# Rebalancing the gathered expert rows over the Vector, Scalar and Pool engines, with a two-bank PSUM work tile, batched gate multiplies and hi/lo splitting of nearly all late dense u tiles

A Trainium2 kernel in Tile, reviewed for correctness before it was run.

## The reference

~~~python
import jax
import jax.numpy as jnp
from jax import lax
import numpy as np
D_MODEL = 1024
BATCH = 1
SEQ = 512
DEPTH = 1
N_MEM = 256
BLOCK = 128
FOX_HEADS = 8
FOX_HD = 64
SWA_HEADS = 8
SWA_KV_HEADS = 2
SWA_HD = 64
WINDOW = 128
MEM_HEADS = 4
MEM_HD = 128
N_BRANCH = 3
PEER_HEADS = 8
N_KEYS = 128
N_EXPERTS = N_KEYS * N_KEYS
PEER_QD = 256
PEER_TOPK = 16
PEER_CHUNK = 128
EPS = 1e-6
NEG_INF = -1e30
FOX_W = FOX_HEADS * FOX_HD
SWA_W = SWA_HEADS * SWA_HD
SWA_KV_W = SWA_KV_HEADS * SWA_HD
MEM_W = MEM_HEADS * MEM_HD
IN_WIDTHS = (FOX_W, FOX_W, FOX_W, FOX_HEADS, SWA_W, SWA_KV_W, SWA_KV_W, MEM_W, N_BRANCH * D_MODEL)
IN_COLS = 3 * FOX_W + FOX_HEADS + SWA_W + 2 * SWA_KV_W + MEM_W + N_BRANCH * D_MODEL
kernel_name = 'hybrid_fox_swa_mem_peer_block'
def rmsnorm(x, g):
    xf = x.astype(jnp.float32)
    y = xf * lax.rsqrt(jnp.mean(xf * xf, axis=-1, keepdims=True) + EPS)
    return (y * g.astype(jnp.float32)).astype(x.dtype)
def head_rmsnorm(x, g):
    xf = x.astype(jnp.float32)
    return xf * lax.rsqrt(jnp.mean(xf * xf, axis=-1, keepdims=True) + EPS) * g.astype(jnp.float32)
def alibi_slopes(n):
    return 2.0 ** (-8.0 * (jnp.arange(n, dtype=jnp.float32) + 1.0) / n)
def fox_attention(q, k, v, log_f):
    B, S, H, d = q.shape
    nb = S // BLOCK
    c = jnp.cumsum(log_f, axis=1).transpose(0, 2, 1)
    q_blocks = q.reshape(B, nb, BLOCK, H, d).transpose(1, 0, 2, 3, 4)
    c_blocks = c.reshape(B, H, nb, BLOCK).transpose(2, 0, 1, 3)
    vf = v.astype(jnp.float32)
    kpos = jnp.arange(S)
    scale = d ** -0.5
    def one_block(args):
        i, q_i, c_i = args
        s = jnp.einsum('bqhd,bkhd->bhqk', q_i, k) * scale
        s = s + (c_i[..., :, None] - c[..., None, :])
        qpos = i * BLOCK + jnp.arange(BLOCK)
        s = jnp.where(kpos[None, :] <= qpos[:, None], s, NEG_INF)
        p = jax.nn.softmax(s, axis=-1)
        return jnp.einsum('bhqk,bkhd->bqhd', p, vf)
    o = lax.map(one_block, (jnp.arange(nb), q_blocks, c_blocks))
    return o.transpose(1, 0, 2, 3, 4).reshape(B, S, H, d)
def swa_attention(q, k, v, sinks, slopes):
    B, S, Hq, d = q.shape
    G = k.shape[2]
    R = Hq // G
    nb = S // BLOCK
    qb = q.reshape(B, nb, BLOCK, G, R, d)
    def band(t):
        t = t.astype(jnp.float32)
        tp = jnp.concatenate([jnp.zeros((B, BLOCK, G, d), jnp.float32), t], axis=1)
        tp = tp.reshape(B, nb + 1, BLOCK, G, d)
        return jnp.concatenate([tp[:, :-1], tp[:, 1:]], axis=2)
    kb = band(k)
    vb = band(v)
    s = jnp.einsum('bnqgrd,bnkgd->bngrqk', qb, kb) * d ** -0.5
    qi = jnp.arange(BLOCK)[:, None]
    kj = jnp.arange(2 * BLOCK)[None, :]
    dist_i = qi + BLOCK - kj
    in_window = (dist_i >= 0) & (dist_i < WINDOW)
    blk_ok = (jnp.arange(nb)[:, None] > 0) | (jnp.arange(2 * BLOCK)[None, :] >= BLOCK)
    mask = in_window[None] & blk_ok[:, None, :]
    s = s - slopes.astype(jnp.float32).reshape(G, R)[:, :, None, None] * dist_i.astype(jnp.float32)
    s = jnp.where(mask[None, :, None, None], s, NEG_INF)
    sink = jnp.broadcast_to(sinks.astype(jnp.float32).reshape(1, 1, G, R, 1, 1), s.shape[:-1] + (1,))
    p = jax.nn.softmax(jnp.concatenate([s, sink], axis=-1), axis=-1)[..., :-1]
    o = jnp.einsum('bngrqk,bnkgd->bnqgrd', p, vb)
    return o.reshape(B, S, Hq, d)
def memory_attention(q, k, v):
    d = q.shape[-1]
    s = jnp.einsum('bshd,bmhd->bhsm', q, k) * d ** -0.5
    p = jax.nn.softmax(s, axis=-1)
    return jnp.einsum('bhsm,bmhd->bshd', p, v.astype(jnp.float32))
def peer_ffn(h, w_q, keys1, keys2, u, v):
    B, S, D = h.shape
    half = PEER_QD // 2
    q = (h @ w_q).astype(jnp.float32).reshape(B, S, PEER_HEADS, 2, half)
    s1 = jnp.einsum('bshd,hkd->bshk', q[..., 0, :], keys1.astype(jnp.float32))
    s2 = jnp.einsum('bshd,hkd->bshk', q[..., 1, :], keys2.astype(jnp.float32))
    v1, i1 = lax.top_k(s1, PEER_TOPK)
    v2, i2 = lax.top_k(s2, PEER_TOPK)
    cand = (v1[..., :, None] + v2[..., None, :]).reshape(B, S, PEER_HEADS, PEER_TOPK * PEER_TOPK)
    sv, si = lax.top_k(cand, PEER_TOPK)
    e1 = jnp.take_along_axis(i1, si // PEER_TOPK, axis=-1)
    e2 = jnp.take_along_axis(i2, si % PEER_TOPK, axis=-1)
    experts = e1 * N_KEYS + e2
    gates = jax.nn.softmax(sv, axis=-1)
    n_act = PEER_HEADS * PEER_TOPK
    n_chunks = (B * S) // PEER_CHUNK
    hc = h.reshape(n_chunks, PEER_CHUNK, D)
    ec = experts.reshape(n_chunks, PEER_CHUNK, n_act)
    gc = gates.reshape(n_chunks, PEER_CHUNK, n_act)
    def chunk(args):
        h_c, e_c, g_c = args
        a = jnp.einsum('cd,ced->ce', h_c.astype(jnp.float32), u[e_c].astype(jnp.float32))
        act = jax.nn.gelu(a, approximate=False) * g_c
        return jnp.einsum('ce,ced->cd', act, v[e_c].astype(jnp.float32))
    out = lax.map(chunk, (hc, ec, gc))
    return out.reshape(B, S, D).astype(h.dtype)
def setup_inputs(seed: int = 0) -> dict:
    key = jax.random.key(seed)
    ks = jax.random.split(key, 25)
    L = DEPTH
    D = D_MODEL
    def nrm(k, shape, scale):
        return scale * jax.random.normal(k, shape, jnp.float32)
    return {
        'x': nrm(ks[0], (BATCH, SEQ, D), 1.0),
        'mem': nrm(ks[1], (BATCH, N_MEM, D), 1.0),
        'norm1_g': 1.0 + nrm(ks[2], (L, D), 0.02),
        'w_in': nrm(ks[3], (L, D, IN_COLS), D ** -0.5),
        'b_gate': nrm(ks[4], (L, N_BRANCH * D), 0.02),
        'b_forget': 2.0 + nrm(ks[5], (L, FOX_HEADS), 0.5),
        'fox_q_g': 1.0 + nrm(ks[6], (L, FOX_HD), 0.02),
        'fox_k_g': 1.0 + nrm(ks[7], (L, FOX_HD), 0.02),
        'swa_q_g': 1.0 + nrm(ks[8], (L, SWA_HD), 0.02),
        'swa_k_g': 1.0 + nrm(ks[9], (L, SWA_HD), 0.02),
        'swa_sinks': nrm(ks[10], (L, SWA_HEADS), 0.5),
        'mem_norm_g': 1.0 + nrm(ks[11], (L, D), 0.02),
        'w_mem_kv': nrm(ks[12], (L, D, 2 * MEM_W), D ** -0.5),
        'mem_q_g': 1.0 + nrm(ks[13], (L, MEM_HD), 0.02),
        'mem_k_g': 1.0 + nrm(ks[14], (L, MEM_HD), 0.02),
        'w_fox_o': nrm(ks[15], (L, FOX_W, D), FOX_W ** -0.5),
        'w_swa_o': nrm(ks[16], (L, SWA_W, D), SWA_W ** -0.5),
        'w_mem_o': nrm(ks[17], (L, MEM_W, D), MEM_W ** -0.5),
        'w_out': nrm(ks[18], (L, D, D), D ** -0.5),
        'norm2_g': 1.0 + nrm(ks[19], (L, D), 0.02),
        'w_peer_q': nrm(ks[20], (L, D, PEER_HEADS * PEER_QD), D ** -0.5),
        'peer_keys1': nrm(ks[21], (L, PEER_HEADS, N_KEYS, PEER_QD // 2), (PEER_QD // 2) ** -0.5),
        'peer_keys2': nrm(ks[22], (L, PEER_HEADS, N_KEYS, PEER_QD // 2), (PEER_QD // 2) ** -0.5),
        'peer_u': nrm(ks[23], (L, N_EXPERTS, D), D ** -0.5),
        'peer_v': nrm(ks[24], (L, N_EXPERTS, D), (PEER_HEADS * PEER_TOPK) ** -0.5),
    }
def reference(x, mem, norm1_g, w_in, b_gate, b_forget, fox_q_g, fox_k_g, swa_q_g, swa_k_g,
              swa_sinks, mem_norm_g, w_mem_kv, mem_q_g, mem_k_g, w_fox_o, w_swa_o, w_mem_o,
              w_out, norm2_g, w_peer_q, peer_keys1, peer_keys2, peer_u, peer_v):
    B, S, D = x.shape
    M = mem.shape[1]
    splits = [int(c) for c in np.cumsum(IN_WIDTHS)[:-1]]
    slopes = alibi_slopes(SWA_HEADS)
    for l in range(DEPTH):
        h = rmsnorm(x, norm1_g[l])
        z = h @ w_in[l]
        fq, fk, fv, ff, sq, sk, sv, mq, gl = jnp.split(z, splits, axis=-1)
        fq = head_rmsnorm(fq.reshape(B, S, FOX_HEADS, FOX_HD), fox_q_g[l])
        fk = head_rmsnorm(fk.reshape(B, S, FOX_HEADS, FOX_HD), fox_k_g[l])
        log_f = jax.nn.log_sigmoid((ff + b_forget[l]).astype(jnp.float32))
        o_fox = fox_attention(fq, fk, fv.reshape(B, S, FOX_HEADS, FOX_HD), log_f)
        o_fox = o_fox.reshape(B, S, FOX_W).astype(x.dtype)
        sq = head_rmsnorm(sq.reshape(B, S, SWA_HEADS, SWA_HD), swa_q_g[l])
        sk = head_rmsnorm(sk.reshape(B, S, SWA_KV_HEADS, SWA_HD), swa_k_g[l])
        o_swa = swa_attention(sq, sk, sv.reshape(B, S, SWA_KV_HEADS, SWA_HD), swa_sinks[l], slopes)
        o_swa = o_swa.reshape(B, S, SWA_W).astype(x.dtype)
        mn = rmsnorm(mem, mem_norm_g[l])
        mk, mv = jnp.split(mn @ w_mem_kv[l], 2, axis=-1)
        mk = head_rmsnorm(mk.reshape(B, M, MEM_HEADS, MEM_HD), mem_k_g[l])
        mq = head_rmsnorm(mq.reshape(B, S, MEM_HEADS, MEM_HD), mem_q_g[l])
        o_mem = memory_attention(mq, mk, mv.reshape(B, M, MEM_HEADS, MEM_HD))
        o_mem = o_mem.reshape(B, S, MEM_W).astype(x.dtype)
        gates = jax.nn.sigmoid((gl + b_gate[l]).astype(jnp.float32)).astype(x.dtype)
        gates = gates.reshape(B, S, N_BRANCH, D)
        merged = (gates[:, :, 0] * (o_fox @ w_fox_o[l])
                  + gates[:, :, 1] * (o_swa @ w_swa_o[l])
                  + gates[:, :, 2] * (o_mem @ w_mem_o[l]))
        x = x + merged @ w_out[l]
        x = x + peer_ffn(rmsnorm(x, norm2_g[l]), w_peer_q[l], peer_keys1[l], peer_keys2[l],
                         peer_u[l], peer_v[l])
    return x
_drawn_inputs = setup_inputs
def setup_inputs(seed=0):
    import zlib
    import numpy as np
    out = dict(_drawn_inputs(seed))
    spreads = {}
    factors = {'norm1_g': 6.286,
     'b_gate': 8.0,
     'fox_q_g': 8.0,
     'fox_k_g': 8.0,
     'swa_q_g': 8.0,
     'swa_k_g': 8.0,
     'swa_sinks': 105.589,
     'mem_norm_g': 8.0,
     'mem_q_g': 8.0,
     'mem_k_g': 8.0,
     'norm2_g': 47.834}
    for name, (base, spread) in spreads.items():
        noise = np.random.default_rng([zlib.crc32(name.encode()), seed]).standard_normal(out[name].shape)
        drawn = base * np.exp(spread * noise) if base else spread * noise
        out[name] = jnp.asarray(drawn.astype(out[name].dtype))
    for name, factor in factors.items():
        out[name] = (out[name] * factor).astype(out[name].dtype)
    return out
~~~

## The kernel before

This version passed the check below.

Parts that the change does not touch are left out, as marked.

~~~python
from contextlib import ExitStack
import concourse.bass as bass
import concourse.tile as tile
from concourse import mybir
from concourse._compat import with_exitstack
F32 = mybir.dt.float32
F32R = mybir.dt.float32r
BF16 = mybir.dt.bfloat16
I32 = mybir.dt.int32
U32 = mybir.dt.uint32
AF = mybir.ActivationFunctionType
OP = mybir.AluOpType
AX = mybir.AxisListType
S, D, NB, KC = 512, 1024, 4, 8
NMEM = 256
EPS = 1e-6
TOPK = 16
PH = 8
NK = 128
NJ = PH * TOPK
NC = 64
GROUPS = ((0,), (1, 2, 3))
BIG = 3
DENSE = (2, 3)
ND = len(DENSE)
TD = 128 * ND
FIRST_U, COVER, DURING, AFTER = 8, 24, 25, 0
PRE_U = 13
KEPT = FIRST_U + COVER
SPILT = (128 - KEPT) // 3
AMONG, UNWEIGHED = 1.0, 14
LAG = FIRST_U + COVER + DURING + AFTER
GA_LATE = 6
URING, URING_V = 6, 3
U_SPLIT = 2
VFAR = 3
PLAIN_ROWS, V_EARLY = 12, 5
GQ_PARTS = 2
RAW_MORE = 5
STEPS_U = 4
SPARE, STEPS_N = 4, 0.8
AHD = 3
GSPLIT = 4
GT = 4
TG = 32
GK = 4
WSLOT = 4 * 264
AHEAD, ROWS_IN, MORE = 4, 5, 2
LATER = 400
PACE = {"search": 20.0, "choose": 8.0, "rows": 3.5}
EARLY_ROWS, PER_ROW = 190, 4.6
@with_exitstack
def tile_block(ctx: ExitStack, tc: tile.TileContext, t: dict, out: bass.AP):
    nc = tc.nc
    V, A, PE, G = nc.vector, nc.scalar, nc.tensor, nc.gpsimd
    consts = ctx.enter_context(tc.tile_pool(name="consts", bufs=1))
    big = ctx.enter_context(tc.tile_pool(name="big", bufs=1))
    small = ctx.enter_context(tc.tile_pool(name="small", bufs=4))
    psum = ctx.enter_context(tc.tile_pool(name="psum", bufs=2, space=bass.MemoryType.PSUM))
    dram = ctx.enter_context(tc.tile_pool(name="dram", bufs=1, space=bass.MemoryType.DRAM))
    wp = ctx.enter_context(tc.tile_pool(name="wp", bufs=3))
    ep = ctx.enter_context(tc.tile_pool(name="ep", bufs=1, side="right"))
    BANKS = {"mm": 2, "tg": 1, "tp": 2, "sc": 2, "acc": 1}
    def bank(tag):
        return psum.tile([128, 512], F32, tag=tag, name=tag, bufs=BANKS[tag])
    side, credit, inside, pace = [iter(())], [0.0], [False], ["search"]
    def pump(part=1.0):
        if inside[0]:
            return
        inside[0] = True
        credit[0] += part * PACE[pace[0]]
        while credit[0] > 0:
            if pace[0] == "search":
                cost = next(side[0], None)
            else:
                with tc.high_priority(-LATER):
                    cost = next(side[0], None)
            if cost is None:
                credit[0] = 0.0
                break
            credit[0] -= cost
        inside[0] = False
    due, share = [0.0], [0.0]
    early, loads = [], [0]
    def load_raw(src, n):
        loads[0] += 1
        pool = early[0] if early and loads[0] % (RAW_MORE + 3) >= 3 else wp
        raw = pool.tile([128, WSLOT], F32, tag="raw", name="raw")
        fill(raw, src, n)
        return raw
    def fill(raw, src, n):
        if len(src.shape) == 3:
            nc.sync.dma_start(raw[:, :n].rearrange("p (c w) -> p c w", c=src.shape[0]), src.rearrange("c p w -> p c w"))
        else:
            nc.sync.dma_start(raw[:, :n], src)
    def load(src, n, w, fetch=None):
        pump()
        raw = (fetch or load_raw)(src, n * w)
        hi = wp.tile([128, WSLOT], F32R, tag="whi", name="whi")
        A.copy(hi[:, :n * w], raw[:, :n * w])
        return raw[:, :n * w], hi[:, :n * w], n, src.shape[0] if len(src.shape) == 3 else 1
    def rest(loaded, pool):
        raw, hi, n, c = loaded
        w = raw.shape[1]
        lo = wp.tile([128, WSLOT], F32R, tag="wlo", name="wlo")[:, :w]
        due[0] += pool
        if due[0] >= 1.0:
            due[0] -= 1.0
            G.tensor_tensor(lo, raw, hi.bitcast(F32), op=OP.subtract)
        else:
            V.tensor_sub(lo, raw, hi.bitcast(F32))
        if c > 1:
            return [x.rearrange("p (c n w) -> p n c w", c=c, n=n) for x in (hi, lo)]
        return [x.rearrange("p (n w) -> p n w", n=n) for x in (hi, lo)]
    def load_split(src, n, w, pool=None, fetch=None):
        return rest(load(src, n, w, fetch), share[0] if pool is None else pool)
    def split(hi, lo, src):
        A.copy(hi, src)
        V.tensor_sub(lo, src, hi.bitcast(F32))
    def mm3(ps, l, r, first=True, last=True):
        (lh, ll), (rh, rl) = l, r
        PE.matmul(ps, lh, rh, start=first, stop=False)
        PE.matmul(ps, lh, rl, start=False, stop=False)
        PE.matmul(ps, ll, rh, start=False, stop=last)
    def small_f(n, tag, bufs=None):
        return small.tile([128, n], F32, tag=tag, name=tag, **({"bufs": bufs} if bufs else {}))
    def wide(tag, nb, dt=F32):
        slot = big.tile([128, (1 if tag == "mg0" else BIG) * D], dt, tag=tag, name=tag)
# ... lines 129 to 131 left out
    def by_k(x):
        return x.rearrange("p (k s) -> p k s", k=KC)
    def chunks(x):
        return [x[:, k] for k in range(x.shape[1])]
    def pair(nb):
        return [by_k(wide(tag, nb, F32R)) for tag in ("hhi", "hlo")]
    xg = by_token(wide("mg0", 1))
    cst = consts.tile([128, 5, 128], F32, name="cst")
# ... lines 140 to 143 left out
    gcol = consts.tile([128, 46], F32, name="gcol")
# ... lines 145 to 147 left out
    eps = consts.tile([128, 24], F32, name="eps")
    V.memset(eps, EPS)
    mhalf = consts.tile([128, 24], F32, name="mhalf")
    V.memset(mhalf, -0.5)
    def rsqrt_mean(ss, n, size):
        v = small.tile([128, 24], F32, tag="rsv", name="rsv")[:, :n]
        y = small.tile([128, 24], F32, tag="rsy", name="rsy")[:, :n]
# ... lines 155 to 157 left out
    def squares(x, dst):
        junk = big.tile([128, D], BF16, tag="junk", name="junk")
        A.activation(junk[:, :x.shape[1]], x, AF.Square, accum_out=dst)
    def new_sums(parts):
        return small.tile([128, BIG, 4], F32, tag="sums", name="sums", bufs=2)[:, :, :parts]
# ... lines 163 to 166 left out
    def diagonals(r, nb):
        dg = small.tile([128, BIG, 128], F32, tag="dg", name="dg", bufs=1)
        for b in range(nb):
            A.activation(dg[:, b], ident, AF.Copy, scale=r[:, b:b + 1])
        return dg
    def turn(xs, g, hi, lo, dg=None, tags=("tp", "sc")):
        w = 128 * len(xs)
        for dc in range(KC):
# ... lines 175 to 182 left out
            if lo:
                V.scalar_tensor_tensor(lo[dc], ps[:, :w], g[:, dc:dc + 1], hi[dc].bitcast(F32),
                                       op0=OP.mult, op1=OP.subtract)
    def norm_t(xs, sums, g, hi, lo, tags=("tp", "sc")):
        turn(xs, g, hi, lo, diagonals(factors(sums, len(xs)), len(xs)), tags)
    xsum = new_sums(2)
# ... lines 189 to 193 left out
    pp = pre.enter_context(tc.tile_pool(name="pp", bufs=2))
    hT = [chunks(by_k(x)) for x in (ep.tile([128, D], F32R, tag="own", name="own"),
                                    pp.tile([128, D], F32R, name="ownlo", bufs=1))]
    norm_t([xg[:, 0]], xsum, g1, *hT)
    identb = consts.tile([128, 128], BF16, name="identb")
    V.tensor_copy(identb, ident)
    hb = consts.tile([128, 24], F32, name="hb")
    nc.sync.dma_start(hb, t["b_gate_cols"])
    hbh = consts.tile([128, 24], F32, name="hbh")
# ... lines 203 to 206 left out
    grow = consts.tile([128, 16], F32, name="grow")
# ... lines 208 to 210 left out
    causb = consts.tile([128, 128], BF16, name="causb")
    V.tensor_copy(causb, caus)
    nsink = consts.tile([128, 8], F32, name="nsink")
    V.tensor_scalar(nsink, sinks, -1.0, None, op0=OP.mult)
    distb = pp.tile([128, 256], BF16, name="distb", bufs=1)
    slope = pp.tile([128, 8, 128], BF16, name="slope", bufs=1)
    raw = wp.tile([128, WSLOT], F32, tag="raw", name="raw")
# ... lines 218 to 232 left out
    def gemm_plain(lhs, src, n, use, fetch):
# ... lines 234 to 244 left out
        use(0, ps)
    def halves(two):
        return two[:, :, :512], two[:, :, 512:]
    def gemm_tr(h, src):
# ... lines 249 to 253 left out
    def heads(lhs, src, nb, nh, hd, pad=0, n=None, also=None, fetch=None):
        z = pp.tile([128, BIG, 4 * 66], F32, tag="qn", name="qn")
        z = z[:, :nb, :nh * (hd + pad)].rearrange("p b (h d) -> p b h d", h=nh)
        ss = small_f(BIG * 4, "hss")[:, :nb * nh]
        def use(b, ps):
            A.copy(z[:, b, :, :hd], ps[:, :nh * hd].rearrange("p (h d) -> p h d", h=nh))
            sq = pp.tile([128, 256], F32, tag="sq", name="sq")[:, :nh * hd]
# ... lines 261 to 287 left out
    def p_t(p, tiles):
# ... lines 289 to 291 left out
        pT = pp.tile([128, 512], F32, tag="pT", name="pT")
        A.copy(pT[:, :tiles * 128], ps[:, :tiles * 128])
        return pT
    def new_p():
        return pp.tile([128, 512], F32, tag="p", name="p")
    def new_oT(g):
        return tuple(pp.tile([128, 4, BIG * 128], F32R, tag=n, name=n, bufs=1)[:, :, :128 * len(GROUPS[g])]
                     for n in ("ohi", "olo"))
    def finish(oT, po, den, nh, hd, i0, lb):
        w = nh * hd
        V.reciprocal(den, den)
        o = pp.tile([128, 512], F32, tag="o", name="o", bufs=1)
# ... lines 304 to 310 left out
    sv = pp.tile([128, NB, 128], F32, name="sv", bufs=1)
    skT = pp.tile([128, 1, S], F32, name="skT", bufs=1)
    xf = consts.tile([128, NB, 8], F32, name="xf")
    cum = consts.tile([128, NB, 8], F32, name="cum")
    def skvf(g, hT):
# ... lines 316 to 324 left out
        ab = small.tile([128, BIG, 8], F32, tag="ab", name="ab", bufs=2)[:, :nb]
# ... lines 326 to 335 left out
    def memory():
# ... lines 337 to 339 left out
        mT = [chunks(big.tile([128, BIG * D], F32R, tag=tag, name="mT")[:, :KC * NMEM].rearrange(
# ... lines 341 to 350 left out
    mkT = pp.tile([128, 4, NMEM], F32, name="mkT", bufs=1)
    mv = pp.tile([128, 2, 512], F32, name="mv", bufs=1)
    fkT, fv = {}, {}
    def new_q(g):
        return pp.tile([128, 4, BIG * 128], F32, tag="qT", name="qT", bufs=1)[:, :, :128 * len(GROUPS[g])]
    def fox_qkv(g, c, hT):
# ... lines 357 to 359 left out
        if g == 0:
            fkT[c] = pp.tile([128, 4, S], F32, tag="kT", name="kT")
            fv[c] = pp.tile([128, NB, 256], F32, tag="v", name="v")
# ... lines 363 to 457 left out
    def new_g(w):
        return pp.tile([128, BIG * 128], F32, tag="g", name="g", bufs=KC)[:, :w]
    def gates(g, i, hT, ccs=range(4)):
        gs = []
        for cc in ccs:
            c0 = 8 * i + 2 * cc
            if len(GROUPS[g]) == 1:
                bias = pp.tile([128, 256], F32, tag="sq", name="bias")
# ... lines 466 to 498 left out
    def mixers(g, hT):
# ... lines 500 to 523 left out
        mT = [by_k(ep.tile([128, D], F32, tag="own", name="own"))] if nb == 1 else pair(nb)
# ... lines 525 to 552 left out
    rstd = ep.tile([128, NB], F32, name="rstd")
    for b in (0, 1):
        eidx[b] = ep.tile([128, NJ], I32, name=f"eidx{b}")
        acts[b] = ep.tile([128, NJ], F32, name=f"acts{b}")
    gates_of = [ep.tile([128, len(bl), TOPK, PH], F32, name=f"gate{g}") for g, bl in enumerate(GROUPS)]
    for g, bl in enumerate(GROUPS):
        for i, b in enumerate(bl):
            gate[b] = gates_of[g][:, i].rearrange("p s h -> p (s h)")
            if b in DENSE:
                chosen[b] = [ep.tile([128, NJ], F32, name=f"e{i}_{b}") for i in (1, 2)]
    class Found:
        def __init__(self, pool, nb):
            self.ids = [pool.tile([128, nb, PH, TOPK], U32, name=f"ids{i}") for i in range(2)]
            self.best = pool.tile([128, nb, PH, TOPK], F32, name="best")
            self.pos = pool.tile([128, nb, PH, TOPK], U32, name="pos")
    ROWS = ((0, 1, 16, 0), (1, 3, 8, 16), (4, 4, 4, 40), (8, 8, 1, 56))
    def search(qq, h2T, f, nb, fetch=None):
        def top16(v, i, src, n):
            tmp = qq.tile([128, 128], F32, tag="tmp", name="tmp")
# ... lines 572 to 577 left out
        def candidates(v12):
            cand = qq.tile([128, nb, NC], F32, tag="cand", name="cand")
# ... lines 580 to 591 left out
        def scores(h):
            s = []
            keys = qq.tile([128, 2, NK], F32, tag="keys", name="keys")
            nc.sync.dma_start(keys, t["keysT"][:, 2 * h:2 * h + 2])
            qp = qq.tile([128, 2, 128 * nb], F32, tag="qp", name="qp")
# ... lines 597 to 607 left out
            for half in range(2):
# ... lines 609 to 612 left out
                sc = qq.tile([128, nb, NK], F32, tag="s", name="s", bufs=2 * (deep + 1))
# ... lines 614 to 618 left out
        for h in range(PH):
# ... lines 620 to 622 left out
            v12 = qq.tile([128, nb, 2, TOPK], F32, tag="v12", name="v12")
            for b in range(nb):
                for half in range(2):
                    top16(v12[:, b, half], f.ids[half][:, b, h], s[half][:, b], NK)
                    yield 1.6
            yield from top_pairs(h - 1)
            pairs[h] = candidates(v12)
        yield from top_pairs(PH - 1)
    def weigh(pool, f, g):
        nb = len(GROUPS[g])
        ex = pool.tile([128, nb, PH, TOPK], F32, name="ex")
        V.tensor_sub(ex, f.best, f.best[:, :, :, 0:1].to_broadcast([128, nb, PH, TOPK]))
        for b in range(nb):
            bf = ex[:, b].rearrange("p h s -> p (h s)")
            A.activation(bf, bf, AF.Exp, scale=rstd[:, GROUPS[g][b]:GROUPS[g][b] + 1])
        yield 0.4
        den = small.tile([128, BIG * PH], F32, tag="gden", name="gden", bufs=1)[:, :nb * PH]
# ... lines 640 to 646 left out
    def iota_of(pool):
        x = pool.tile([128, TOPK * NJ // 2], F32, name="iota_k")
        nc.sync.dma_start(x, t["c_iota_k"])
        return x.bitcast(BF16).rearrange("p (k s) -> p k s", k=TOPK)
    def choose(bp, f, lb, iota_k, dst):
        def new(tag, dt=F32):
            return bp.tile([128, PH, TOPK], dt, tag=tag, name=tag)
        sh, p3, p2, ri, rj = new("sh", U32), new("p3"), new("p2"), new("ri"), new("rj")
        V.tensor_scalar(sh, f.pos[:, lb], 3, None, op0=OP.logical_shift_right)
        V.tensor_scalar(p3, sh, -1.0, 0.0, op0=OP.add, op1=OP.max)
        V.tensor_scalar(sh, f.pos[:, lb], 2, None, op0=OP.logical_shift_right)
        V.tensor_copy(p2, f.pos[:, lb])
        yield 0.6
        V.scalar_tensor_tensor(p3, sh, -6.0, p3, op0=OP.add, op1=OP.max)
        V.scalar_tensor_tensor(ri, p2, -48.0, p3, op0=OP.add, op1=OP.max)
        yield 0.4
        V.tensor_scalar(rj, ri, 4.0, 24.0, op0=OP.mult, op1=OP.add)
        V.tensor_scalar(p3, ri, 8.0, 8.0, op0=OP.mult, op1=OP.add)
        V.scalar_tensor_tensor(rj, ri, 16.0, rj, op0=OP.mult, op1=OP.min)
        yield 0.6
        V.scalar_tensor_tensor(rj, ri, 48.0, rj, op0=OP.add, op1=OP.min)
        V.tensor_tensor(rj, rj, p3, op=OP.min)
        V.tensor_sub(rj, p2, rj)
        for i, r in enumerate((ri, rj)):
            yield 0.6
            rb = bp.tile([128, TOPK, PH], BF16, tag="rb", name="rb")
            V.tensor_copy(rb, r.rearrange("p h s -> p s h"))
            idb = bp.tile([128, TOPK, PH], BF16, tag="idb", name="idb")
            V.tensor_copy(idb, f.ids[i][:, lb].rearrange("p h k -> p k h"))
            hot = bp.tile([128, TOPK, TOPK, PH], BF16, tag="hot", name="hot")
            hv = hot.rearrange("p k s h -> p k (s h)")
            V.tensor_tensor(hv, rb.rearrange("p s h -> p (s h)")[:, None, :].to_broadcast([128, TOPK, NJ]),
                            iota_k, op=OP.is_equal)
            yield 1.6
            V.tensor_tensor(hot, hot, idb[:, :, None, :].to_broadcast([128, TOPK, TOPK, PH]), op=OP.mult)
            yield 1.4
            for n in (8, 4, 2):
# ... lines 684 to 686 left out
    def numbers_of(pool, f, lb, b, iota_k):
        g2r = pool.tile([128, D], F32, name="g2r")
        row = t["g2_row"]
        nc.sync.dma_start(g2r, bass.AP(tensor=row.tensor, offset=row.offset, ap=[[0, 128], [1, D]]))
        e = [pool.tile([128, NJ], F32, tag=f"e{i}", name=f"e{i}") for i in range(2)]
        yield from choose(pool, f, lb, iota_k, e)
        V.scalar_tensor_tensor(e[0], e[0], float(NK), e[1], op0=OP.mult, op1=OP.add)
        V.tensor_copy(eidx[b], e[0])
        if b == 0:
            h2n[0] = h2n[1] = ep.tile([128, D], F32, tag="own", name="own")
        V.scalar_tensor_tensor(h2n[b], x1[b], rstd[:, b:b + 1], g2r, op0=OP.mult, op1=OP.mult)
        yield 1.3
    JOBS = [(b, tab, j) for b in (0, 1) for tab in "uv" for j in range(NJ)]
    known, issued, done, ahead, flying, rpool = [2 * NJ], [0], [0], [AHEAD], {}, []
    def step(apart=False):
        while issued[0] < min(known[0], done[0] + ahead[0] + 1):
            n = issued[0]
            issued[0] += 1
            b, tab, j = JOBS[n]
            if ahead[0] > AHEAD and n % (ROWS_IN + MORE) >= ROWS_IN:
                r = wp.tile([128, WSLOT], F32, tag="raw", name="row")[:, :D]
            else:
                r = rpool[0].tile([128, D], F32, tag="row", name="row", bufs=ROWS_IN)
            G.indirect_dma_start(out=r, out_offset=None, in_=t["peer_" + tab],
                                 in_offset=bass.IndirectOffsetOnAxis(ap=eidx[b][:, j:j + 1], axis=0))
            flying[n] = r
        n = done[0]
        done[0] += 1
        b, tab, j = JOBS[n]
        r, c = flying.pop(n), slice(j, j + 1)
        if tab == "u":
            scr = big.tile([128, D], BF16, tag="junk", name="scr")
            tc.keep_in_program_order(
                V.scalar_tensor_tensor(scr, r, 1.0, h2n[b], op0=OP.mult, op1=OP.mult, accum_out=acts[b][:, c]))
            if j == NJ - 1:
                A.activation(acts[b], acts[b], AF.Gelu)
                V.tensor_mul(acts[b], acts[b], gate[b])
        elif apart:
            A.activation(r, r, AF.Copy, scale=acts[b][:, c])
            G.tensor_tensor(x1[b], x1[b], r, op=OP.add)
        else:
            tc.keep_in_program_order(
                V.scalar_tensor_tensor(x1[b], r, acts[b][:, c], x1[b], op0=OP.mult, op1=OP.add))
    def beside():
        kept = ExitStack()
        f = Found(kept.enter_context(tc.tile_pool(name="ia", bufs=1, side="right")), 1)
        with tc.tile_pool(name="qa", bufs=2, side="right") as qq:
            h2T = chunks(qq.tile([128, KC, 128], F32, name="aT", bufs=1))
            turn([x1[0]], g2, h2T, None)
            V.tensor_copy(rstd[:, 0:1], factors(sums, 1))
            yield 0.0
            lent, turns = by_token(wide("mg1", BIG)), [0]
            def fetch(src, n):
                i = turns[0] % (BIG + 1)
                turns[0] += 1
                raw = lent[:, i] if i < BIG else qq.tile([128, D], F32, tag="raw", name="raw", bufs=1)
# ... lines 743 to 747 left out
        with tc.tile_pool(name="ca", bufs=1, side="right") as pool:
# ... lines 749 to 752 left out
        pace[0], share[0] = "rows", 0.0
        credit[0] += 20.0
        rpool.append(ctx.enter_context(tc.tile_pool(name="rows", bufs=1, side="right")))
        while done[0] < EARLY_ROWS:
            step()
            yield 1.4
    later = []
    def get_x():
        xg, xsum = by_token(wide("mg1", BIG)), new_sums(1)
        for lb, b in enumerate(GROUPS[1]):
            nc.sync.dma_start(xg[:, lb], t["x"][b * 128:(b + 1) * 128])
            squares(xg[:, lb], xsum[:, lb])
        hT = [chunks(x) for x in pair(BIG)]
        norm_t([xg[:, b] for b in range(BIG)], xsum, g1, *hT)
        later.append(hT)
    with tc.tile_pool(name="ra", bufs=RAW_MORE, side="right") as ra:
        early.append(ra)
        xb, sums = mixers(0, hT)
        early.pop()
    x1[0] = xb[:, 0]
    hT, = later
    side[0] = beside()
    next(side[0])
    share[0] = 0.5
    xb, sums = mixers(1, hT)
    side[0] = iter(())
    for lb, b in enumerate(GROUPS[1]):
        x1[b] = xb[:, lb]
    pre.close()
    dp = ctx.enter_context(tc.tile_pool(name="dp", bufs=2))
    build = ExitStack()
    found = build.enter_context(tc.tile_pool(name="ib", bufs=1))
    gq, acc, late, v_raw, u_raw = {}, {}, [], {}, {}
    soon = dp.tile([128, LAG + 1 - GA_LATE, TD], F32, name="ga", bufs=1)
    def ga(k):
        s = k % (LAG + 1)
        return soon[:, s] if s <= LAG - GA_LATE else late[0][:, s - (LAG + 1 - GA_LATE)]
    def fetch_u(k):
        if k < PRE_U:
            u_raw[k] = soon[:, 4 * k:4 * k + 4].rearrange("p a b -> p (a b)")
            tc.keep_in_program_order(nc.sync.dma_start(u_raw[k], t["uT"][k]))
            return
        s = (k - PRE_U) % URING if k < LAG else (k - LAG + 1 + (LAG - 1 - PRE_U) % URING) % URING_V
        if s % BIG == 0:
            if k - PRE_U < URING:
                u_ring[s // BIG] = by_token(wide(("hhi", "hlo")[s // BIG], BIG))
        u_raw[k] = u_ring[s // BIG][:, s % BIG]
        if k > LAG + 2:
            tc.keep_in_program_order(nc.scalar.dma_start(u_raw[k], t["uT"][k]))
        else:
            nc.sync.dma_start(u_raw[k], t["uT"][k])
    u_ring, u_next = [None, None], [0]
    def fetch_u_to(k):
        while u_next[0] <= min(k, NK - 1):
            fetch_u(u_next[0])
            u_next[0] += 1
    def split_u(k):
        return k >= LAG and (k - LAG) % U_SPLIT > 0
    def dense_u(k):
        if k >= FIRST_U:
            fetch_u_to(min(max(k, PRE_U) + URING - 1, LAG) if k < LAG else k)
        w = u_raw.pop(k)
        if split_u(k):
            hi, lo = (gp[0].tile([128, D], F32R, tag=tag, name=tag, bufs=1) for tag in ("uhi", "ulo"))
            A.copy(hi, w)
            yield
            V.tensor_sub(lo, w, hi.bitcast(F32))
            yield
            ps, hi, lo = bank("mm"), *(x.rearrange("p (n w) -> p n w", n=KC) for x in (hi, lo))
            for dc in range(KC):
                mm3(ps[:, :TD], (hi[:, dc], lo[:, dc]), [x[dc] for x in h2s], dc == 0, dc == KC - 1)
            A.activation(ga(k), ps[:, :TD], AF.Gelu)
            return
        w = w.rearrange("p (n w) -> p n w", n=KC)
        yield
        ps = bank("mm")
        for dc in range(KC):
            PE.matmul(ps[:, :TD], w[:, dc], h2f[dc], start=dc == 0, stop=dc == KC - 1)
            yield
        A.activation(ga(k), ps[:, :TD], AF.Gelu)
    f = Found(found, BIG)
    h2T = [chunks(x) for x in pair(BIG)]
    h2f = chunks(dp.tile([128, KC, TD], F32, name="h2f", bufs=1))
    k_u, share[0] = 0, 0.0
    with tc.tile_pool(name="qb", bufs=2) as qq:
        turn([x1[b] for b in GROUPS[1]], g2, *h2T)
        spent, dg, credit[0] = 0.0, None, 0.0
        for cost in search(qq, h2T, f, BIG):
            spent += cost
            if dg is None and spent > 12.0:
                V.tensor_copy(rstd[:, 1:NB], factors(sums, BIG))
                dg = diagonals(rstd[:, 2:NB], ND)
                turn([x1[b] for b in DENSE], g2, h2f, None, dg)
            while u_next[0] < PRE_U and spent > 6.0 * u_next[0]:
                fetch_u_to(u_next[0])
            credit[0] += cost
            while credit[0] >= PER_ROW and NJ <= done[0] < known[0]:
                credit[0] -= PER_ROW
                with tc.high_priority(-LATER):
                    step(apart=True)
            if k_u < FIRST_U and spent > 104.0 / FIRST_U * (k_u + 1):
                list(dense_u(k_u))
                k_u += 1
    assert k_u == FIRST_U, (k_u, spent)
    cp = build.enter_context(tc.tile_pool(name="cp", bufs=1))
    ctx.enter_context(tc.manual_schedule(engines={mybir.EngineType.Pool, mybir.EngineType.DVE, mybir.EngineType.PE}))
    gd = [dram.tile([128, NK // GK, 128 // TG, GK * TG], F32, name=f"gd{i}") for i in range(ND)]
    slots, sides, stage = {}, {}, {}
    numbers = bank("tg")[:, :NK]
    V.tensor_copy(numbers, iota)
    iota_k = iota_of(cp)
    def turn_block(i):
        ps = bank("acc")
        b = DENSE[i]
        for k, src in enumerate((*chosen[b], gate[b])):
            PE.transpose(ps[:, k * 128:(k + 1) * 128], src, ident)
        eT = sp.tile([128, 3, 128], F32, tag="eT", name="eT", bufs=2)
        A.copy(eT.rearrange("p a b -> p (a b)"), ps[:, :384])
        slots[i] = eT
    def tokens(n):
        i, q = divmod(n, 128 // GT)
        return i, q * GT, slice(q * GT, (q + 1) * GT)
    def build_sides(n):
        i, _, ts = tokens(n)
        eT = slots[i]
        o = sp.tile([128, 2, GT, NK], F32, tag="o", name="o", bufs=AHD + 1)
        V.tensor_tensor(o, numbers[:, None, None, :].to_broadcast([128, 2, GT, NK]),
                        eT[:, :2, ts, None].to_broadcast([128, 2, GT, NK]), op=OP.is_equal)
        for u in range(GT):
            A.activation(o[:, 0, u], o[:, 0, u], AF.Copy, scale=eT[:, 2, ts.start + u:ts.start + u + 1])
        sides[n] = o
    def spread(n):
        i, t0, _ = tokens(n)
        o = sides.pop(n)
        if t0 % TG == 0:
            stage[0] = [wp.tile([128, WSLOT], F32, tag=tag, name="st")[:, :SPILT * TG].rearrange(
                "p (k t) -> p k t", t=TG) for tag in (("whi", "wlo") * 3)[n // (TG // GT) % 2 * 3:][:3]]
        ps = bank(("sc", "tp")[n % 2]).rearrange("p (t k) -> p t k", t=4)
        for u in range(GT):
            PE.matmul(ps[:, u], o[:, 1, u], o[:, 0, u], start=True, stop=True)
        c = t0 % TG
        kept = soon[:, :KEPT, i * 128 + t0:i * 128 + t0 + GT]
        V.tensor_mul(kept, ps[:, :, :KEPT].rearrange("p t k -> p k t"), kept)
        for hf in range(3):
            k0 = KEPT + hf * SPILT
            A.copy(stage[0][hf][:, :, c:c + GT], ps[:, :, k0:k0 + SPILT].rearrange("p t k -> p k t"))
        if c + GT == TG:
            for hf in range(3):
                k0 = KEPT + hf * SPILT
                nc.sync.dma_start(gd[i][:, k0 // GK:(k0 + SPILT) // GK, t0 // TG],
                                  stage[0][hf].rearrange("p (a k) t -> p a (k t)", k=GK))
    def get_gates(k, part):
        k -= k % GK
        if not KEPT <= k < NK or not 0 <= part < GQ_PARTS:
            return
        if part == 0:
            gq["raw"] = gp[0].tile([128, ND, 128 // TG, GK * TG], F32, tag="gq", name="gq")
            gq[k] = gq["raw"].rearrange("p i g (k t) -> p (i g) k t", k=GK)
        n = ND * (128 // TG) // GQ_PARTS
        i, g = divmod(part * n, 128 // TG)
        tc.keep_in_program_order(
            nc.sync.dma_start(gq["raw"][:, i, g:g + n].rearrange("p g k -> p (g k)"),
                              gd[i][:, k // GK, g:g + n].rearrange("p g k -> p (g k)")))
    def fetch_v(k):
        if k < NK:
            pool, n = (gp[0], 1) if k % SPARE == SPARE - 1 else (wp, None)
            tag = "last" if n else "raw"
            raw = pool.tile([128, D if n else WSLOT], F32, tag=tag, name=tag, **({"bufs": n} if n else {}))
            v_raw[k] = raw[:, :D]
            nc.sync.dma_start(v_raw[k], t["peer_v"][k * NK:(k + 1) * NK])
    def operands(k):
        fetch_v(k + VFAR)
        if k % GK == 0:
            for part in range(GQ_PARTS):
                get_gates(k + GK, part)
        raw, a = v_raw.pop(k), ga(k)
        if k >= KEPT:
            m = gq[k - k % GK][:, :, k % GK]
            g = a.rearrange("p (g t) -> p g t", t=TG)
            V.tensor_mul(g, m, g)
        ah = gp[0].tile([128, TD], F32R, tag="ah", name="ah")
        al = gp[0].tile([128, TD], F32R, tag="al", name="al")
        A.copy(ah, a)
        hi = wp.tile([128, WSLOT], F32R, tag="whi", name="whi")[:, :D]
        A.copy(hi, raw)
        yield
        w = [x[:, 0] for x in rest((raw, hi, 1, 1), 0.0)]
        V.tensor_sub(al, a, ah.bitcast(F32))
        yield w, ah, al
    def dense_v(k, w, ah, al):
        if k == 0:
            tags = ["tp", "tp", "sc", "sc"]
            for i in range(ND):
                for hf in range(2):
                    acc[i, hf] = bank(tags.pop())
        for i in range(ND):
            tok = slice(i * 128, i * 128 + 128)
            for hf in range(2):
                d = slice(hf * 512, hf * 512 + 512)
                mm3(acc[i, hf], (ah[:, tok], al[:, tok]), (w[0][:, d], w[1][:, d]), k == 0, k == NK - 1)
    NBAT = ND * 128 // GT
    PER = 128 // GT
    while k_u < FIRST_U + COVER:
        if k_u == FIRST_U + UNWEIGHED:
            list(weigh(cp, f, 1))
        list(dense_u(k_u))
        k_u += 1
    ahead[0] = AHEAD + MORE
    credit[0] = 0.0
    for job in (*(choose(cp, f, lb, iota_k, chosen[DENSE[lb - 1]]) for lb in (1, 2)), numbers_of(cp, f, 0, 1, iota_k)):
        for cost in job:
            credit[0] += cost
            while credit[0] >= AMONG and done[0] < known[0]:
                credit[0] -= AMONG
                step()
    known[0] = len(JOBS)
    build.close()
    lp = ctx.enter_context(tc.tile_pool(name="late", bufs=1))
    late.append(lp.tile([128, GA_LATE, TD], F32, name="late"))
    spreading = ExitStack()
    sp = spreading.enter_context(tc.tile_pool(name="sp", bufs=1))
    tile_u = None
    turn_block(0)
    for n in range(AHD):
        build_sides(n)
    credit[0] = 0.0
    for n in range(AHD, NBAT + AHD):
        if n < NBAT:
# ... lines 981 to 983 left out
        if n == NBAT - V_EARLY:
            for k in range(VFAR):
                fetch_v(k)
        credit[0] += STEPS_N
        while credit[0] >= 1.0 and done[0] < known[0]:
            credit[0] -= 1.0
            step()
        if (n + 4) % PER == 0 and n + 4 < NBAT:
            turn_block((n + 4) // PER)
        spread(n - AHD)
        for _ in range(STEPS_U):
            if tile_u is None and FIRST_U + COVER + n * DURING // NBAT >= k_u:
                tile_u = dense_u(k_u)
                next(tile_u)
                k_u += 1
            elif tile_u is not None and next(tile_u, 1):
                tile_u = None
    for _ in tile_u or ():
# ... lines 1002 to 1004 left out
    gp = [ctx.enter_context(tc.tile_pool(name="gp", bufs=2))]
    while k_u < LAG:
        list(dense_u(k_u))
        k_u += 1
    fetch_u_to(LAG + 2)
    start, ready = done[0], list(operands(0))[1]
    assert start >= 2 * NJ
    nc.sync.dma_start(out[0:128], x1[0])
    h2s = [x.rearrange("p (k t) -> p k t", t=TD) for x in (wide("hlo", BIG, F32R), wide("mg0", 1, F32R))]
    h2s = chunks(h2s[0][:, :KC]), chunks(h2s[0][:, KC:]) + chunks(h2s[1])
    for dc in range(KC):
        split(h2s[0][dc], h2s[1][dc], h2f[dc])
    begun = []
    for k in range(NK):
        now, coming, us = ready, operands(k + 1) if k + 1 < NK else None, begun
        if coming:
            next(coming)
        while done[0] < min(len(JOBS), start + (len(JOBS) - start) * (k + 1) // (NK - 4)):
            step()
        begun = []
        while k_u < min(NK, LAG + (NK - LAG) * (k + 1) // (NK - 5)):
            assert not begun and not (split_u(k_u) and any(split_u(n) for _, n in us))
            begun.append((dense_u(k_u), k_u))
            next(begun[-1][0])
            if split_u(k_u):
                next(begun[-1][0])
            k_u += 1
        ready = next(coming) if coming else None
        for u, n in us:
            list(u)
            fetch_u_to(n + URING_V)
        dense_v(k, *now)
    nc.sync.dma_start(out[128:256], x1[1])
    for i, b in enumerate(DENSE):
        for hf in range(2):
            d = slice(hf * 512, hf * 512 + 512)
            V.tensor_add(x1[b][:, d], x1[b][:, d], acc[i, hf])
            nc.sync.dma_start(out[b * 128:(b + 1) * 128, d], x1[b][:, d])
def _layout(i):
    import numpy as np
    i = {k: np.ascontiguousarray(v) for k, v in i.items()}
    f = np.float32
    def chunks(w, width):
        k, n = w.shape
        return np.ascontiguousarray(
            w.reshape(k // 128, 128, n // width, width).transpose(2, 1, 0, 3)).reshape(n // width, 128, -1)
    def halves(w, width):
        return np.stack([chunks(w[:512], width), chunks(w[512:], width)], axis=1)
    w = i["w_in"][0]
    order = [0, 4, 1, 5, 2, 6, 3, 7]
# ... lines 1055 to 1059 left out
    a = {
# ... lines 1061 to 1063 left out
        "w_skvf": halves(np.concatenate([skv, ff], axis=1), 264)[0],
        "w_tr": chunks(gl, 128),
        "w_o": np.concatenate([chunks(o, 256) for o in (i["w_fox_o"][0], wo_s, i["w_mem_o"][0])]),
        "w_out": halves(i["w_out"][0], 256),
        "w_mem": halves(i["w_mem_kv"][0], 256),
        "w_pq": chunks(i["w_peer_q"][0], 128),
        "keysT": np.stack([i["peer_keys1"][0], i["peer_keys2"][0]], axis=1).reshape(16, 128, 128).transpose(2, 0, 1),
        "peer_u": i["peer_u"][0],
# ... lines 1072 to 1077 left out
    def col(v, n):
        return np.concatenate([v] * n + [np.ones(128 - n * len(v), f)])[:, None]
    cols = [i[n][0].reshape(8, 128).T for n in ("norm1_g", "norm2_g", "mem_norm_g")]
    cols += [col(i[n][0], r) for n, r in (("fox_q_g", 1), ("fox_k_g", 1), ("swa_q_g", 2), ("swa_k_g", 2),
# ... lines 1082 to 1094 left out
    def words(v):
        half = (v.astype(f).view(np.uint32) >> 16).astype(np.uint16)
        return np.tile(half.view(f)[None], (128, 1))
    a["c_iota_k"] = words(np.repeat(np.arange(TOPK), NJ))
    a["c_iota_n"] = words(np.repeat(np.arange(NK), GT))
    return {k: np.ascontiguousarray(v) for k, v in a.items()}
def kernel(**inputs):
    import concourse.bacc as _bacc
    import concourse.tile as _tile
    from concourse.bass_utils import run_bass_kernel_spmd as _run
    nc = _bacc.Bacc("TRN2", target_bir_lowering=False, num_devices=1)
    arrays, aps = {}, {}
    for name, a in _layout(inputs).items():
        arrays[f"in_{name}_dram"] = a
        aps[name] = nc.dram_tensor(f"in_{name}_dram", a.shape, mybir.dt.from_np(a.dtype), kind="ExternalInput").ap()
    res = nc.dram_tensor("out_0_dram", (S, D), F32, kind="ExternalOutput").ap()
# ... lines 1111 to 1115 left out
~~~

## The change

The change takes load and SBUF port pressure off the Vector engine. The single-bank tags "tg" and "acc" become one two-bank PSUM tile. Once the mixers are done, that tile holds the running sum of the v rows or a copy of `h2n[1]` for the u rows. Some rows go to the Scalar and Pool engines instead, and the gate multiply handles up to four key rows in one instruction. Every dense u tile after `LAG` uses the three-product split form, with a second pair of split buffers in the slot that `h2f` leaves.

~~~diff
--- before.py
+++ after.py
@@ -31,15 +31,14 @@
 AMONG, UNWEIGHED = 1.0, 14
 LAG = FIRST_U + COVER + DURING + AFTER
 GA_LATE = 6
 URING, URING_V = 6, 3
-U_SPLIT = 2
 VFAR = 3
 PLAIN_ROWS, V_EARLY = 12, 5
 GQ_PARTS = 2
 RAW_MORE = 5
 STEPS_U = 4
-SPARE, STEPS_N = 4, 0.8
+SPARE, STEPS_N = 4, 0.95
 AHD = 3
 GSPLIT = 4
 GT = 4
 TG = 32
@@ -47,9 +46,9 @@
 WSLOT = 4 * 264
 AHEAD, ROWS_IN, MORE = 4, 5, 2
 LATER = 400
 PACE = {"search": 20.0, "choose": 8.0, "rows": 3.5}
-EARLY_ROWS, PER_ROW = 190, 4.6
+EARLY_ROWS, PER_ROW = 183, 4.6
 @with_exitstack
 def tile_block(ctx: ExitStack, tc: tile.TileContext, t: dict, out: bass.AP):
     nc = tc.nc
     V, A, PE, G = nc.vector, nc.scalar, nc.tensor, nc.gpsimd
@@ -59,10 +58,13 @@
     psum = ctx.enter_context(tc.tile_pool(name="psum", bufs=2, space=bass.MemoryType.PSUM))
     dram = ctx.enter_context(tc.tile_pool(name="dram", bufs=1, space=bass.MemoryType.DRAM))
     wp = ctx.enter_context(tc.tile_pool(name="wp", bufs=3))
     ep = ctx.enter_context(tc.tile_pool(name="ep", bufs=1, side="right"))
-    BANKS = {"mm": 2, "tg": 1, "tp": 2, "sc": 2, "acc": 1}
+    BANKS = {"mm": 2, "tp": 2, "sc": 2}
+    two = psum.tile([128, D], F32, name="two", bufs=1)
     def bank(tag):
+        if tag not in BANKS:
+            return two[:, :512] if tag == "tg" else two[:, 512:]
         return psum.tile([128, 512], F32, tag=tag, name=tag, bufs=BANKS[tag])
     side, credit, inside, pace = [iter(())], [0.0], [False], ["search"]
     def pump(part=1.0):
         if inside[0]:
@@ -697,9 +699,15 @@
         V.scalar_tensor_tensor(h2n[b], x1[b], rstd[:, b:b + 1], g2r, op0=OP.mult, op1=OP.mult)
         yield 1.3
     JOBS = [(b, tab, j) for b in (0, 1) for tab in "uv" for j in range(NJ)]
     known, issued, done, ahead, flying, rpool = [2 * NJ], [0], [0], [AHEAD], {}, []
-    def step(apart=False):
+    begun_v, scaled, vacant = set(), [], [False]
+    def beside_vector():
+        while scaled:
+            b, r = scaled.pop(0)
+            V.tensor_copy(r[:, 0:1], r[:, 0:1])
+            G.tensor_tensor(x1[b], x1[b], r, op=OP.add)
+    def step(apart=False, later=False):
         while issued[0] < min(known[0], done[0] + ahead[0] + 1):
             n = issued[0]
             issued[0] += 1
             b, tab, j = JOBS[n]
@@ -713,21 +721,40 @@
         n = done[0]
         done[0] += 1
         b, tab, j = JOBS[n]
         r, c = flying.pop(n), slice(j, j + 1)
-        if tab == "u":
+        if tab == "u" and b and j == 0:
+            A.copy(two, h2n[b])
+        if tab == "u" and apart:
+            G.tensor_tensor(r, r, h2n[b], op=OP.mult)
+            A.activation(r, r, AF.Copy, accum_out=acts[b][:, c])
+        elif tab == "u":
             scr = big.tile([128, D], BF16, tag="junk", name="scr")
             tc.keep_in_program_order(
-                V.scalar_tensor_tensor(scr, r, 1.0, h2n[b], op0=OP.mult, op1=OP.mult, accum_out=acts[b][:, c]))
-            if j == NJ - 1:
+                V.scalar_tensor_tensor(scr, r, 1.0, two if b else h2n[b], op0=OP.mult, op1=OP.mult,
+                                       accum_out=acts[b][:, c]))
+        elif apart:
+            A.activation(r, r, AF.Copy, scale=acts[b][:, c])
+            if later:
+                scaled.append((b, r))
+            else:
+                G.tensor_tensor(x1[b], x1[b], r, op=OP.add)
+        elif not vacant[0]:
+            tc.keep_in_program_order(
+                V.scalar_tensor_tensor(x1[b], r, acts[b][:, c], x1[b], op0=OP.mult, op1=OP.add))
+        elif b not in begun_v:
+            begun_v.add(b)
+            tc.keep_in_program_order(V.tensor_scalar(two, r, acts[b][:, c], None, op0=OP.mult))
+        else:
+            tc.keep_in_program_order(
+                V.scalar_tensor_tensor(two, r, acts[b][:, c], two, op0=OP.mult, op1=OP.add))
+        if j == NJ - 1:
+            if tab == "u":
                 A.activation(acts[b], acts[b], AF.Gelu)
                 V.tensor_mul(acts[b], acts[b], gate[b])
-        elif apart:
-            A.activation(r, r, AF.Copy, scale=acts[b][:, c])
-            G.tensor_tensor(x1[b], x1[b], r, op=OP.add)
-        else:
-            tc.keep_in_program_order(
-                V.scalar_tensor_tensor(x1[b], r, acts[b][:, c], x1[b], op0=OP.mult, op1=OP.add))
+            else:
+                beside_vector()
+                V.tensor_add(x1[b], x1[b], two)
     def beside():
         kept = ExitStack()
         f = Found(kept.enter_context(tc.tile_pool(name="ia", bufs=1, side="right")), 1)
         with tc.tile_pool(name="qa", bufs=2, side="right") as qq:
@@ -775,8 +802,9 @@
     next(side[0])
     share[0] = 0.5
     xb, sums = mixers(1, hT)
     side[0] = iter(())
+    vacant[0] = True
     for lb, b in enumerate(GROUPS[1]):
         x1[b] = xb[:, lb]
     pre.close()
     dp = ctx.enter_context(tc.tile_pool(name="dp", bufs=2))
@@ -784,10 +812,12 @@
     found = build.enter_context(tc.tile_pool(name="ib", bufs=1))
     gq, acc, late, v_raw, u_raw = {}, {}, [], {}, {}
     soon = dp.tile([128, LAG + 1 - GA_LATE, TD], F32, name="ga", bufs=1)
     def ga(k):
-        s = k % (LAG + 1)
-        return soon[:, s] if s <= LAG - GA_LATE else late[0][:, s - (LAG + 1 - GA_LATE)]
+        return ga_run(k, 1)[:, 0]
+    def ga_run(k, n):
+        s, edge = k % (LAG + 1), LAG + 1 - GA_LATE
+        return soon[:, s:min(s + n, edge)] if s < edge else late[0][:, s - edge:min(s - edge + n, GA_LATE)]
     def fetch_u(k):
         if k < PRE_U:
             u_raw[k] = soon[:, 4 * k:4 * k + 4].rearrange("p a b -> p (a b)")
             tc.keep_in_program_order(nc.sync.dma_start(u_raw[k], t["uT"][k]))
@@ -806,15 +836,18 @@
         while u_next[0] <= min(k, NK - 1):
             fetch_u(u_next[0])
             u_next[0] += 1
     def split_u(k):
-        return k >= LAG and (k - LAG) % U_SPLIT > 0
+        return k > LAG
     def dense_u(k):
         if k >= FIRST_U:
             fetch_u_to(min(max(k, PRE_U) + URING - 1, LAG) if k < LAG else k)
         w = u_raw.pop(k)
         if split_u(k):
-            hi, lo = (gp[0].tile([128, D], F32R, tag=tag, name=tag, bufs=1) for tag in ("uhi", "ulo"))
+            if k % 2:
+                hi, lo = (gp[0].tile([128, D], F32R, tag=tag, name=tag, bufs=1) for tag in ("uhi", "ulo"))
+            else:
+                hi, lo = halves_u[0][:, 0], halves_u[0][:, 1]
             A.copy(hi, w)
             yield
             V.tensor_sub(lo, w, hi.bitcast(F32))
             yield
@@ -831,9 +864,10 @@
             yield
         A.activation(ga(k), ps[:, :TD], AF.Gelu)
     f = Found(found, BIG)
     h2T = [chunks(x) for x in pair(BIG)]
-    h2f = chunks(dp.tile([128, KC, TD], F32, name="h2f", bufs=1))
+    h2f = chunks(dp.tile([128, KC, TD], F32, tag="h2f", name="h2f", bufs=1))
+    halves_u = []
     k_u, share[0] = 0, 0.0
     with tc.tile_pool(name="qb", bufs=2) as qq:
         turn([x1[b] for b in GROUPS[1]], g2, *h2T)
         spent, dg, credit[0] = 0.0, None, 0.0
@@ -857,13 +891,14 @@
     cp = build.enter_context(tc.tile_pool(name="cp", bufs=1))
     ctx.enter_context(tc.manual_schedule(engines={mybir.EngineType.Pool, mybir.EngineType.DVE, mybir.EngineType.PE}))
     gd = [dram.tile([128, NK // GK, 128 // TG, GK * TG], F32, name=f"gd{i}") for i in range(ND)]
     slots, sides, stage = {}, {}, {}
-    numbers = bank("tg")[:, :NK]
+    numbers = bank("tp")[:, :NK]
+    turned = bank("tp")
     V.tensor_copy(numbers, iota)
     iota_k = iota_of(cp)
     def turn_block(i):
-        ps = bank("acc")
+        ps = turned
         b = DENSE[i]
         for k, src in enumerate((*chosen[b], gate[b])):
             PE.transpose(ps[:, k * 128:(k + 1) * 128], src, ident)
         eT = sp.tile([128, 3, 128], F32, tag="eT", name="eT", bufs=2)
@@ -886,9 +921,9 @@
         o = sides.pop(n)
         if t0 % TG == 0:
             stage[0] = [wp.tile([128, WSLOT], F32, tag=tag, name="st")[:, :SPILT * TG].rearrange(
                 "p (k t) -> p k t", t=TG) for tag in (("whi", "wlo") * 3)[n // (TG // GT) % 2 * 3:][:3]]
-        ps = bank(("sc", "tp")[n % 2]).rearrange("p (t k) -> p t k", t=4)
+        ps = bank("sc").rearrange("p (t k) -> p t k", t=4)
         for u in range(GT):
             PE.matmul(ps[:, u], o[:, 1, u], o[:, 0, u], start=True, stop=True)
         c = t0 % TG
         kept = soon[:, :KEPT, i * 128 + t0:i * 128 + t0 + GT]
@@ -925,12 +960,17 @@
         if k % GK == 0:
             for part in range(GQ_PARTS):
                 get_gates(k + GK, part)
         raw, a = v_raw.pop(k), ga(k)
-        if k >= KEPT:
-            m = gq[k - k % GK][:, :, k % GK]
-            g = a.rearrange("p (g t) -> p g t", t=TG)
-            V.tensor_mul(g, m, g)
+        if k >= KEPT and k % GK == 0:
+            assert k + GK <= k_u - len(begun)
+            i = 0
+            while i < GK:
+                run = ga_run(k + i, GK - i)
+                n = run.shape[1]
+                g = run.rearrange("p k (g t) -> p k g t", t=TG)
+                V.tensor_mul(g, gq[k][:, :, i:i + n].rearrange("p g k t -> p k g t"), g)
+                i += n
         ah = gp[0].tile([128, TD], F32R, tag="ah", name="ah")
         al = gp[0].tile([128, TD], F32R, tag="al", name="al")
         A.copy(ah, a)
         hi = wp.tile([128, WSLOT], F32R, tag="whi", name="whi")[:, :D]
@@ -957,15 +997,21 @@
             list(weigh(cp, f, 1))
         list(dense_u(k_u))
         k_u += 1
     ahead[0] = AHEAD + MORE
-    credit[0] = 0.0
+    credit[0], pairs = 0.0, 0
     for job in (*(choose(cp, f, lb, iota_k, chosen[DENSE[lb - 1]]) for lb in (1, 2)), numbers_of(cp, f, 0, 1, iota_k)):
         for cost in job:
             credit[0] += cost
-            while credit[0] >= AMONG and done[0] < known[0]:
-                credit[0] -= AMONG
+            while credit[0] >= 2.0 * AMONG and done[0] < known[0] - 3:
+                credit[0] -= 2.0 * AMONG
+                pairs += 1
+                beside_vector()
                 step()
+                step()
+                if pairs % 2:
+                    step(apart=True, later=True)
+    beside_vector()
     known[0] = len(JOBS)
     build.close()
     lp = ctx.enter_context(tc.tile_pool(name="late", bufs=1))
     late.append(lp.tile([128, GA_LATE, TD], F32, name="late"))
@@ -986,9 +1032,9 @@
                 fetch_v(k)
         credit[0] += STEPS_N
         while credit[0] >= 1.0 and done[0] < known[0]:
             credit[0] -= 1.0
-            step()
+            step(apart=done[0] % 4 == 0)
         if (n + 4) % PER == 0 and n + 4 < NBAT:
             turn_block((n + 4) // PER)
         spread(n - AHD)
         for _ in range(STEPS_U):
@@ -1013,22 +1059,22 @@
     h2s = [x.rearrange("p (k t) -> p k t", t=TD) for x in (wide("hlo", BIG, F32R), wide("mg0", 1, F32R))]
     h2s = chunks(h2s[0][:, :KC]), chunks(h2s[0][:, KC:]) + chunks(h2s[1])
     for dc in range(KC):
         split(h2s[0][dc], h2s[1][dc], h2f[dc])
+    halves_u.append(dp.tile([128, 2, D], F32R, tag="h2f", name="u2", bufs=1))
     begun = []
     for k in range(NK):
         now, coming, us = ready, operands(k + 1) if k + 1 < NK else None, begun
         if coming:
             next(coming)
         while done[0] < min(len(JOBS), start + (len(JOBS) - start) * (k + 1) // (NK - 4)):
             step()
         begun = []
-        while k_u < min(NK, LAG + (NK - LAG) * (k + 1) // (NK - 5)):
-            assert not begun and not (split_u(k_u) and any(split_u(n) for _, n in us))
+        while k_u < min(NK, LAG + (NK - LAG) * (k + 1) // (NK - 6)):
+            assert not begun
             begun.append((dense_u(k_u), k_u))
             next(begun[-1][0])
-            if split_u(k_u):
-                next(begun[-1][0])
+            next(begun[-1][0])
             k_u += 1
         ready = next(coming) if coming else None
         for u, n in us:
             list(u)
~~~

## The check

The check is the build for the chip, then a run in the instruction-level simulator with its race detector on. The run must end, and the outputs must be finite and agree with the reference within bounds. The ways it can end:

A. it passes
B. a data race: two accesses to the same memory (SBUF, PSUM or DRAM) that nothing orders, a PSUM bank conflict among them
C. a semaphore race: a wait that different increments can meet, or an increment or clear that is not ordered with a wait and can change what the wait sees
D. deadlock or hang: instructions wait on each other for ever, whether the build finds the cycle, the simulator stops, or the run times out
E. NaN or inf turns up in an output or on the way
F. wrong values: finite, but they differ from the reference by more than the check allows
G. a read of memory that was never written or still holds another tile's data, or an access out of bounds
H. the build refuses the kernel: no space, an operand or instruction that the hardware rules do not allow, or a check of the builder such as low-precision accumulation
I. the chip stops the program with an error

## The review, before the run

**PSUM budget.** "mm", "tp" and "sc" take two banks each and `two` is 1024 fp32, which is two banks, so the total is eight. `two[:, :512]` and `two[:, 512:]` are each one whole bank, so matmuls into them stay legal. Every Vector instruction that touches `two` has only one PSUM tensor input, and its writes into `two` are fp32.

**Life of `two` after `vacant`.**
- The search-time rows are all `apart=True` and do not touch it.
- The first plain v row of block 0 is the first step of the choose loop. It initialises with `V.tensor_scalar(two, ...)`.
- `done[0] < known[0] - 3` with at most three steps leaves `done` at 255 or less, so row 255 falls in the spread loop.
- 255 % 4 = 3, so row 255 is plain. `beside_vector()` and `V.tensor_add(x1[b], x1[b], two)` follow.
- Row 256 then runs `A.copy(two, h2n[b])`, and row 384 restarts with `tensor_scalar`. Tile orders all of these as accesses to one tile.

**"tp" banks.** `numbers` and `turned` hold both. `spread` now uses only "sc". `dense_v(0)` takes "tp" and "sc" after the last readers of each.

**Row slots against Pool order.** Pool is scheduled by hand, so a gather that waits for a slot freed only by a later Pool add would hang.
- A row deferred by `later=True` is flushed by `beside_vector()` before the next `step()` issues a gather, so in steady state this cannot happen. Seven rows in flight fit five "row" slots and two "raw" slots.
- The doubtful moment is the jump of `ahead` from 4 to 6. Rows d..d+3 sit in "row" slots, and up to five more gathers (d+4..d+8) may want that tag before the add for d+2.
- Rows d and d+1 are freed by Vector. Because slots come from a free pool, d+3 and d+4 are also freed by Vector without waiting for Pool. The gathers proceed, at worst with a stall.

**Pool and Scalar u rows.** `G.tensor_tensor(r, r, h2n[b])` followed by a Copy with `accum_out` fills one column of `acts[1]`. The Gelu at row 383 comes after all columns.

**`h2f` slot reuse.** Both tiles are 8 KiB. With `STEPS_U` = 4 over 64 trips and ten slots per tile, `dense_u(57)` already starts in the spread loop and is drained after it. Even otherwise it would finish at k = 2. The first write of `u2` is for key row 58 at k = 3, after every reader of `h2f`.

**Split buffers.** Odd rows use `uhi`/`ulo` and even rows use `u2`. At most one u tile begins per trip (71/122 < 1), so `assert not begun` holds. Tile n is listed before n+2 begins.

**Batched gates.** `assert k + GK <= k_u - len(begun)` is tightest at k = 124. Tile 127 begins at trip 121 and ends at trip 122, so at trip 123 the test is 128 <= 128. At k = 120 at least 125 tiles are done against 124 needed. `ga_run` cuts at slots 52 and 58, and both operands are [128, n, 8, 32].

**u ring.** Row 60 goes to the slot of 57 and row 61 to that of 58. Both are fetched after `list(u)` for 58.

**Raw slots.** The `PLAIN_ROWS`/`V_EARLY` margin is 7 trips at 0.95, or about 6 rows. Even a late drain would only delay a `fetch_v`.

**Numerics.** All new sums are fp32. The split form was already in use for half of these tiles.

**Least trusted place.** `bank("tg")` and `bank("acc")` used to return a fresh tile each call. If hidden mixer or search code kept one live across `pump()` or across another call, Tile delayed the newcomer. With the single `two`, the later write would overwrite the earlier data in program order. With one buffer per tag such overlap would only have cost stalls, so it is unlikely, but the omitted lines leave it open. Second is the `ahead` jump, which rests on free-pool slots.

Chances: A 0.74, B 0.03, C 0.01, D 0.08, E 0.01, F 0.07, G 0.02, H 0.03, I 0.01.

Forecast: A.

## The result

The version passed the check. It also gave the right result on a Trainium2 chip.

## Why

No run with a part left out is shown. What follows rests on the code, the pass and the right result on the chip.

**The two-bank tile.** `two` has four users in turn. `vacant[0] = True` comes after `mixers(1, hT)`, and the rows run during the second search are v rows of block 0 taken with `step(apart=True)`, which do not touch `two` before row 255. The first plain v row of block 0 then starts the sum with `V.tensor_scalar(two, r, ...)`, so nothing left by the mixers enters it.

Row 255 ends that sum with `V.tensor_add(x1[b], x1[b], two)`. Row 256 is the next row in code order, and its `A.copy(two, h2n[b])` therefore comes after that read. The spread loop makes 64 trips at 0.95, about 60 rows, starting from at most 255. Row 384 therefore falls in the last loop, is plain, and restarts the sum. Starting with the accumulating form instead would have added old mixer data, or `h2n[1]` for block 1 (not run).

**The guard on three steps.** Two or three steps now follow one test. `done[0] < known[0] - 3` leaves `done` at 255 or less. With the old test `done[0] < known[0]`, a group starting at 255 would reach row 256 while `known` is still 256. That row would not have been issued, and `flying.pop(n)` would fail while building (not run).

**Pool order at the jump of `ahead`.** Let d be the next row. Rows d to d+3 hold four of the five "row" slots. In the worst case for that tag, d+4 to d+8 all want one.
- The gathers for d+7 and d+8 precede the deferred Pool add of d+2 in code, so they must not need the slot of d+2.
- Row d+4 takes the free slot, and d+5, d+6, d+7 and d+8 can take those of d, d+1, d+3 and d+4.
- Vector frees these four, and its work on them needs no later Pool instruction.
- `beside_vector()` puts the add of d+2 before the next pair's gathers.

Were more rows deferred before a flush, a gather could need a slot held by an add behind it on Pool (not run).

**Batched gates.** The multiply at key row k now needs the Gelu results up to k+3. The assertion reads `begun` before the trip resets it, so `k_u - len(begun)` counts finished tiles. At `k` = 124, tested in trip 123, tile 127 has begun in trip 121 and finished in trip 122, and 128 <= 128 holds.

With the old divisor `NK - 5`, tile 127 would begin in trip 122. At the test it would still be in `begun`, and 128 <= 127 would stop the build (not run). The change to `NK - 6` is therefore needed by the batching.

**Split buffers.** Tile 59 begins in trip 5 and tile 60 in trip 6. In trip 6 the halves of 60 are written in code before `list(u)` reads those of 59, so with one pair and `bufs=1` the writes for 60 would have to wait for those reads. Odd tiles use "uhi"/"ulo" and even tiles use `halves_u[0]`.

That buffer takes the slot of `h2f`, which is safe because `split_u` returns `k > LAG`. Tile 57 is the last plain reader and is finished before the loop. The first write of `u2` is for tile 58, in trip 3.

**What stays open.** The omitted mixer and search lines may call `bank("tg")` or `bank("acc")` in ways not visible. The pass shows that no harmful overlap occurred, but not how close one was. Whether the `ahead` jump stalls Pool, and whether the change saves time, is not shown.

## On a chip

The Trainium skill's PSUM page says that two engines touching one bank and quadrant at once raise an error and can return wrong data, so the ordering around `two`, shared by Scalar and Vector, must also hold under real timing. The reported chip run gave the right result, which closes this for that run; repeated runs and chip timing are not shown.

## The review in hindsight

The forecast was right. What decided it was counting at the edges: "Tile 127 begins at trip 121 and ends at trip 122, so at trip 123 the test is 128 <= 128", and the same kind of count for rows 255, 256 and 384.

The doubt over the `ahead` jump was closed by asking which engine frees each slot: "d+3 and d+4 are also freed by Vector without waiting for Pool". That is the right question for a Pool queue in fixed order.

The review counted the `- 3` in the choose loop but did not say what else it prevents: it keeps row 256 from being popped before it is issued. Nor did it note that the old divisor `NK - 5` would have failed the new assertion.

Its least trusted place, hidden callers of `bank("tg")` and `bank("acc")`, was a fair doubt. The remark that such overlap "would only have cost stalls, so it is unlikely" is a weak inference, since a kernel can live with stalls. The printed code does not settle that point; the pass and the chip result speak for it.

## What to carry to other kernels

When a work tile becomes one long-lived buffer with several roles, list each role's first write and last read in code order, and check that each role starts with an overwrite. When a step is batched or looks further ahead, recount the tightest last trip, because a pacing constant that was merely safe may become exact. When an engine's order is fixed, check that each waiting allocation has a slot of its own that is freed without a later instruction of that same engine, directly or through another engine's wait.
